# A change to a kernel

A Trainium2 kernel in Tile. Each change is traced through the code before it is run; then its result is given, and at the end why.

## The reference

~~~python
import math
import jax, jax.numpy as jnp
from jax import lax
import numpy as np
D_MODEL = 1024
BATCH = 1
SEQ = 2048
DEPTH = 1
HEAD_DIM = 64
ATTN_WIDTH = D_MODEL // 2
CONV_WIDTH = D_MODEL // 4
POOL_WIDTH = D_MODEL // 4
MIX_WIDTH = ATTN_WIDTH + CONV_WIDTH + POOL_WIDTH
N_Q_HEADS = ATTN_WIDTH // HEAD_DIM
N_KV_HEADS = 2
KV_WIDTH = N_KV_HEADS * HEAD_DIM
CONV_K = 3
POOL_WINDOWS = (2, 4, 8, 16)
POOL_GROUP = POOL_WIDTH // len(POOL_WINDOWS)
IN_WIDTH = ATTN_WIDTH + 2 * KV_WIDTH + 3 * CONV_WIDTH + POOL_WIDTH
D_FF = 4 * D_MODEL
WINDOW = 128
BLOCK = 128
N_BUCKETS = 32
MAX_DISTANCE = 128
EPS = 1e-6
NEG = -1e30
kernel_name = "hymba_style_conv_swa_pool_hybrid"
def rmsnorm(x, g):
    xf = x.astype(jnp.float32)
    y = xf * lax.rsqrt(jnp.mean(xf * xf, axis=-1, keepdims=True) + EPS)
    return (y * g.astype(jnp.float32)).astype(x.dtype)
def t5_causal_bucket(dist):
    n = jnp.maximum(dist, 0)
    max_exact = N_BUCKETS // 2
    nf = jnp.maximum(n, 1).astype(jnp.float32)
    large = max_exact + (jnp.log(nf / max_exact) / math.log(MAX_DISTANCE / max_exact)
                         * (N_BUCKETS - max_exact)).astype(jnp.int32)
    large = jnp.minimum(large, N_BUCKETS - 1)
    return jnp.where(n < max_exact, n, large)
def sliding_window_attention(q, k, v, sinks, rel_bias):
    B, S = q.shape[0], q.shape[1]
    nb = S // BLOCK
    G = N_Q_HEADS // N_KV_HEADS
    qb = q.reshape(B, nb, BLOCK, N_KV_HEADS, G, HEAD_DIM)
    kb = k.reshape(B, nb, BLOCK, N_KV_HEADS, HEAD_DIM)
    vb = v.reshape(B, nb, BLOCK, N_KV_HEADS, HEAD_DIM)
    pad = ((0, 0), (1, 0), (0, 0), (0, 0), (0, 0))
    k_band = jnp.concatenate([jnp.pad(kb, pad)[:, :-1], kb], axis=2)
    v_band = jnp.concatenate([jnp.pad(vb, pad)[:, :-1], vb], axis=2)
    scale = 1.0 / math.sqrt(HEAD_DIM)
    scores = jnp.einsum('bnqhgd,bnkhd->bnhgqk', qb, k_band).astype(jnp.float32) * scale
    qi = jnp.arange(BLOCK, dtype=jnp.int32)[:, None] + BLOCK
    kj = jnp.arange(2 * BLOCK, dtype=jnp.int32)[None, :]
    dist = qi - kj
    bias = rel_bias.astype(jnp.float32)[t5_causal_bucket(dist)]
    bias = jnp.transpose(bias, (2, 0, 1)).reshape(N_KV_HEADS, G, BLOCK, 2 * BLOCK)
    band_ok = (dist >= 0) & (dist < WINDOW)
    kpos = jnp.arange(nb, dtype=jnp.int32)[:, None] * BLOCK - BLOCK + kj
    valid = band_ok[None] & (kpos >= 0)[:, None, :]
    scores = jnp.where(valid[None, :, None, None], scores + bias, NEG)
    sink = sinks.astype(jnp.float32).reshape(1, 1, N_KV_HEADS, G, 1, 1)
    m = jnp.maximum(jnp.max(scores, axis=-1, keepdims=True), sink)
    p = jnp.exp(scores - m)
    denom = jnp.sum(p, axis=-1, keepdims=True) + jnp.exp(sink - m)
    probs = (p / denom).astype(v.dtype)
    out = jnp.einsum('bnhgqk,bnkhd->bnqhgd', probs, v_band)
    return out.reshape(B, S, ATTN_WIDTH)
def short_conv_mixer(b_gate, c_gate, hc, conv_w):
    u = c_gate * hc
    y = lax.conv_general_dilated(
        u, conv_w[:, None, :].astype(u.dtype), window_strides=(1,),
        padding=[(CONV_K - 1, 0)], dimension_numbers=('NWC', 'WIO', 'NWC'),
        feature_group_count=CONV_WIDTH)
    return b_gate * y
def multiscale_pool_mixer(p, pool_w, pool_scale):
    B, S = p.shape[0], p.shape[1]
    pf = p.astype(jnp.float32)
    cs = jnp.pad(jnp.cumsum(pf, axis=1), ((0, 0), (1, 0), (0, 0)))
    t = jnp.arange(S, dtype=jnp.int32)
    means = []
    for gi, w in enumerate(POOL_WINDOWS):
        csg = cs[:, :, gi * POOL_GROUP:(gi + 1) * POOL_GROUP]
        upper = csg[:, 1:]
        lower = jnp.pad(csg, ((0, 0), (w - 1, 0), (0, 0)))[:, :S]
        count = jnp.minimum(t + 1, w).astype(jnp.float32)[None, :, None]
        means.append((upper - lower) / count)
    pooled = jnp.concatenate(means, axis=-1) - pf
    pooled = pooled.reshape(B, S, len(POOL_WINDOWS), POOL_GROUP)
    mixed = jnp.einsum('bsgc,gcd->bsgd', pooled, pool_w.astype(jnp.float32)).reshape(B, S, POOL_WIDTH)
    return (mixed * pool_scale.astype(jnp.float32)).astype(p.dtype)
def setup_inputs(seed: int = 0) -> dict:
    key = jax.random.key(seed)
    ks = jax.random.split(key, 14)
    f32 = jnp.float32
    nrm = lambda k, shape, s: jax.random.normal(k, shape, f32) * s
    return {
        "x": nrm(ks[0], (BATCH, SEQ, D_MODEL), 1.0),
        "norm1": 1.0 + nrm(ks[1], (DEPTH, D_MODEL), 0.02),
        "w_in": nrm(ks[2], (DEPTH, D_MODEL, IN_WIDTH), D_MODEL ** -0.5),
        "conv_w": nrm(ks[3], (DEPTH, CONV_K, CONV_WIDTH), CONV_K ** -0.5),
        "sinks": nrm(ks[4], (DEPTH, N_Q_HEADS), 0.5),
        "pool_w": nrm(ks[5], (DEPTH, len(POOL_WINDOWS), POOL_GROUP, POOL_GROUP), POOL_GROUP ** -0.5),
        "pool_scale": 1.0 + nrm(ks[6], (DEPTH, POOL_WIDTH), 0.02),
        "w_out": nrm(ks[7], (DEPTH, MIX_WIDTH, D_MODEL), MIX_WIDTH ** -0.5),
        "norm2": 1.0 + nrm(ks[8], (DEPTH, D_MODEL), 0.02),
        "w1": nrm(ks[9], (DEPTH, D_MODEL, D_FF), D_MODEL ** -0.5),
        "w2": nrm(ks[10], (DEPTH, D_FF, D_MODEL), D_FF ** -0.5),
        "rel_bias": nrm(ks[11], (N_BUCKETS, N_Q_HEADS), 0.2),
        "final_norm": 1.0 + nrm(ks[12], (D_MODEL,), 0.02),
    }
def reference(x, norm1, w_in, conv_w, sinks, pool_w, pool_scale, w_out, norm2, w1, w2, rel_bias, final_norm):
    splits = np.cumsum([ATTN_WIDTH, KV_WIDTH, KV_WIDTH, CONV_WIDTH, CONV_WIDTH, CONV_WIDTH]).tolist()
    for l in range(DEPTH):
        h = rmsnorm(x, norm1[l])
        proj = h @ w_in[l]
        q, k, v, b_gate, c_gate, hc, p = jnp.split(proj, splits, axis=-1)
        attn_out = sliding_window_attention(q, k, v, sinks[l], rel_bias)
        conv_out = short_conv_mixer(b_gate, c_gate, hc, conv_w[l])
        pool_out = multiscale_pool_mixer(p, pool_w[l], pool_scale[l])
        mixed = jnp.concatenate([attn_out, conv_out, pool_out], axis=-1)
        x = x + mixed @ w_out[l]
        h2 = rmsnorm(x, norm2[l])
        x = x + jnp.square(jax.nn.relu(h2 @ w1[l])) @ w2[l]
    return rmsnorm(x, final_norm)
_drawn_inputs = setup_inputs
def setup_inputs(seed=0):
    import zlib
    import numpy as np
    out = dict(_drawn_inputs(seed))
    spreads = {}
    factors = {'norm1': 3.039,
     'sinks': 64.0,
     'pool_scale': 30.387,
     'norm2': 13.27,
     'rel_bias': 3.468,
     'final_norm': 8.313}
    for name, (base, spread) in spreads.items():
        noise = np.random.default_rng([zlib.crc32(name.encode()), seed]).standard_normal(out[name].shape)
        drawn = base * np.exp(spread * noise) if base else spread * noise
        out[name] = __import__('jax').numpy.asarray(drawn.astype(out[name].dtype))
    for name, factor in factors.items():
        out[name] = (out[name] * factor).astype(out[name].dtype)
    return out
~~~

## The kernel

This version passes the check below. Parts that the changes do not touch are left out, as marked.

~~~python
import math
from contextlib import ExitStack
import numpy as np
import concourse.bass as bass
import concourse.tile as tile
from concourse import mybir
from concourse._compat import with_exitstack
from concourse.masks import make_identity
F32 = mybir.dt.float32
F32R = mybir.dt.float32r
I32 = mybir.dt.int32
AF = mybir.ActivationFunctionType
ALU = mybir.AluOpType
AX = mybir.AxisListType
PSUM = bass.MemoryType.PSUM
DRAM = bass.MemoryType.DRAM
P = 128
D = 1024
KC = D // P
S = 2048
T = 512
NB = S // T
HD = 64
NH = 8
NKV = 2
DFF = 4096
NBUCKET = 32
MAXDIST = 128
WINDOW = 128
EPS = 1e-6
NEG = -1e30
# ... lines 32 to 37 stand in the diff
PIW = 32
PIC = 34
PSK = PIC + 32
NPAR = PSK + NH
IN_ORDER = (4, 0, 1, 5, 2, 3, 12, 13, 8, 10, 6, 9, 11, 7)
# ... lines 43 to 56 stand in the diff
def tile_trunk(
    ctx: ExitStack,
    tc: tile.TileContext,
    xT: bass.AP,
    win: bass.AP,
    wout: bass.AP,
    w1: bass.AP,
    w2: bass.AP,
# ... lines 65 to 68 left out
    outT: bass.AP,
):
    nc = tc.nc
    pe, act, dve, gp, sp = nc.tensor, nc.scalar, nc.vector, nc.gpsimd, nc.sync
    cst = ctx.enter_context(tc.tile_pool(name="cst", bufs=1, side="left"))
    wp = ctx.enter_context(tc.tile_pool(name="wp", bufs=2, side="left"))
    dr = ctx.enter_context(tc.tile_pool(name="dr", bufs=1, space=DRAM))
# ... lines 76 to 169 stand in the diff
        while len(parts) <= min(i + ahead, len(plan) - 1):
            w_split()
        flush()
        return parts[i]
    def flush():
        while late:
            late.pop(0)()
    def mm3(ps, hi, lo, xh, xl, first, last):
        pe.matmul(ps, hi, xh, start=first, stop=False)
        pe.matmul(ps, hi, xl, start=False, stop=False)
        pe.matmul(ps, lo, xh, start=False, stop=last)
    prm = cst.tile([P, NPAR], F32, name="prm")
    ident = cst.tile([P, P], F32, name="ident")
# ... lines 183 to 189 stand in the diff
    pB, sB = opened("pB", bufs=1, side="left")
    ps_mm, s1 = opened("ps_mm", bufs=3, space=PSUM)
    ps_sc, s2 = opened("ps_sc", bufs=1, space=PSUM)
    ps_tr, s3 = opened("ps_tr", bufs=2, space=PSUM)
    ps_av, s4 = opened("ps_av", bufs=1, space=PSUM)
    def tmp(name):
# ... lines 196 to 207 stand in the diff
        dve.tensor_scalar(
            out=y.bitcast(I32), in0=t.bitcast(I32), scalar1=-0.5, scalar2=1597463007.0,
            op0=ALU.mult, op1=ALU.add,
        )
        for it in range(3):
            dve.tensor_tensor(out=t, in0=y, in1=y, op=ALU.mult)
            dve.tensor_tensor(out=t, in0=t, in1=v, op=ALU.mult)
            dve.scalar_tensor_tensor(
                out=(r if it == 2 else y), in0=t, scalar=1.5, in1=y, op0=ALU.add, op1=ALU.mult
            )
    def row_store(r, a, t0, w, psp, tag, name, t):
        n = r.shape[-1]
        ps = psp.tile([P, T], F32, tag=tag, name=f"pr_{name}")
        pe.transpose(ps[:n, :P], r, ident)
        t = t[:n, :P]
        act.copy(t, ps[:n, :P])
        m, rest = w // P, w % P
        row = rows[a][:, t0 : t0 + w]
        def store():
            sp.dma_start(row[:, : m * P].rearrange("o (n u) -> (o n) u", n=m), t[:m])
            if rest:
                sp.dma_start(row[:, m * P :], t[m : m + 1, P - rest :])
        late.append(store)
    def row_load(out, a, t0):
        w = out.shape[-1]
        sp.dma_start(out, rows[a][:, t0 : t0 + w].to_broadcast([P, w]))
    def bcast(r, w, psp, tag, name):
        ps = psp.tile([P, T], F32, tag=tag, name=f"pbc_{name}")[:, :w]
        for j, o in enumerate(starts(w)):
            a = j * P - o
            pe.matmul(ps[:, j * P : o + P], r[:, j : j + 1].to_broadcast([P, P]), ident[:, a:], start=True, stop=True)
        return ps
    xr, xhl, rbs, nacc = {}, {}, {}, {}
    def norm_load(b, k):
        t = pA.tile([P, T], F32, tag="xr", name=f"xr{b}_{k}", bufs=KC)
        sp.dma_start(t, xT[k * P : (k + 1) * P, b * T : (b + 1) * T])
        xr[b, k] = t
    def norm_square(b, k, eng):
        if k == 0:
            nacc[b] = pB.tile([P, T], F32, tag="acc", name=f"acc{b}")
            act.activation(nacc[b], xr[b, k], AF.Square)
            return
        sq = tmp(f"sq{b}_{k}")
        act.activation(sq, xr[b, k], AF.Square)
        eng.tensor_tensor(out=nacc[b], in0=nacc[b], in1=sq, op=ALU.add)
# ... lines 253 to 259 stand in the diff
            act.copy(rbs[b], bcast(nr[b], T, ps_tr, "tr", f"n1_{b}"))
        else:
            row_load(rbs[b], "n1", b * T)
    def norm_apply(b, k):
        if k == 0:
            xhl[b] = (
                pA.tile([P, KC, T], F32R, tag="xh", name=f"xh{b}"), pA.tile([P, KC, T], F32R, tag="xl", name=f"xl{b}")
            )
        xh, xl = xhl[b]
        g = prm[:, PG1 + k : PG1 + k + 1]
        if b == 0:
            act.activation(xh[:, k], xr[b, k], AF.Copy, scale=g)
            dve.scalar_tensor_tensor(
                out=xl[:, k], in0=xr[b, k], scalar=g, in1=f32(xh[:, k]), op0=ALU.mult, op1=ALU.subtract
            )
            return
        hf = tmp(f"hf{b}_{k}")
        dve.scalar_tensor_tensor(out=hf, in0=xr[b, k], scalar=g, in1=rbs[b], op0=ALU.mult, op1=ALU.mult)
        act.copy(xh[:, k], hf)
        dve.tensor_tensor(out=xl[:, k], in0=hf, in1=f32(xh[:, k]), op=ALU.subtract)
    dve.memset(ones, 1.0 / D)
    warm = cst.tile([P, 1], F32, name="warm")
    act.dma_start(prm, par)
    act.activation(warm, ones, AF.Exp)
    for k in range(KC):
# ... lines 285 to 290 stand in the diff
            norm_apply(0, k)
        if k < 6:
            w_split(dve)
        if k >= 2:
            norm_square(0, k - 2, gp)
    bias = pA.tile([P, NH, 2 * P], F32, name="bias")
    def build_bias():
        oh = pA.tile([P, ELEN], F32, tag="pth", name="oh", bufs=3)
        rl = pA.tile([P, NH], F32, name="rl")
        gp.memset(oh, 0.0)
        gp.memset(rl, 1.0)
        sp.dma_start(oh[0 : NBUCKET + 1], oneh)
        sp.dma_start(rl[0:NBUCKET], rel)
        ps = ps_tr.tile([P, T], F32, tag="tr", name="pse")
# ... lines 305 to 323 left out
    VV = pA.tile([P, 5, NKV, P], F32R, name="VV")
# ... lines 325 to 331 left out
    def start_first(tiles):
        ws = [(w_next(0), w_next(0)) for _ in tiles]
        xh, xl = xhl[0]
        pss = [ps_mm.tile([P, T], F32, tag="mm", name=f"pj0_{i}") for i in tiles]
        for step in range(KC + 2 * len(tiles) - 2):
            for n, (w, ps) in enumerate(zip(ws, pss)):
                k = step - 2 * n
                if 0 <= k < KC:
                    hi, lo = w[k // HC]
                    mm3(ps, hi[:, k % HC], lo[:, k % HC], xh[:, k], xl[:, k], k == 0, k == KC - 1)
        first.update(zip(tiles, pss))
    def proj(b, i, mid=None, bank=None):
# ... lines 344 to 346 left out
        else:
            xh, xl = xhl[b]
            ps = ps_mm.tile([P, T], F32, tag="mm", name=f"pj{b}_{i}") if bank is None else bank
            for k in range(KC):
                if k % HC == 0:
                    hi, lo = w_next()
# ... lines 353 to 378 left out
    def do_v(b, ps):
# ... lines 380 to 384 left out
        pt = ps_tr.tile([P, T], F32, tag="tr", name=f"pvt{b}")
# ... lines 386 to 388 left out
        for g in range(NKV):
            hi, lo = VV[:, 1:5, g, g * HD : (g + 1) * HD], VV[:, 1:5, g, (1 - g) * HD : (2 - g) * HD]
# ... lines 391 to 437 left out
            ps = ps_tr.tile([P, T], F32, tag="tr", name=f"pt{b}_{j}_{g}_{kh}")
# ... lines 439 to 452 left out
    def att_out(b, j, g, av, eng):
# ... lines 454 to 458 left out
        hi = mxh[rows, 4:8, j * P : (j + 1) * P]
        lo = mxl[rows, 4:8, j * P : (j + 1) * P]
        act.copy(hi, o)
        eng.tensor_tensor(out=lo, in0=o, in1=f32(hi), op=ALU.subtract)
# ... lines 463 to 469 left out
        (dve if b else gp).tensor_tensor(out=uu[:, i, 2:], in0=ps, in1=ct[i], op=ALU.mult)
# ... lines 471 to 482 left out
        gp.tensor_tensor(out=mxl[:, 2 + i], in0=o, in1=f32(mxh[:, 2 + i]), op=ALU.subtract)
    def do_p(b, i, ps):
# ... lines 485 to 488 left out
        def add(o, src, rows, lo, sh, dst0=0):
            gp.tensor_tensor(
                out=o[rows, lo:], in0=src[rows, lo:], in1=src[rows, lo - sh : 16 + T - sh], op=ALU.add
            )
# ... lines 493 to 520 left out
        gp.tensor_tensor(out=ol, in0=o, in1=f32(oh), op=ALU.subtract)
# ... lines 522 to 524 left out
        ps = ps_tr.tile([P, T], F32, tag="tr", name=f"ppm{b}_{i}")
# ... lines 526 to 531 left out
    acc2 = {}
    def out_proj(b, c):
        xo = pB.tile([P, T], F32, tag="xo", name=f"xo{b}_{c}", bufs=2)
        ps = ps_mm.tile([P, T], F32, tag="mm", name=f"po{b}_{c}")
        for k in range(KC):
            if k % HC == 0:
                hi, lo = w_next()
            if k == 0:
                sp.dma_start(xo, xT[c * P : (c + 1) * P, b * T : (b + 1) * T])
            mm3(ps, hi[:, k % HC], lo[:, k % HC], mxh[:, k], mxl[:, k], k == 0, k == KC - 1)
        dve.tensor_tensor(out=xo, in0=ps, in1=xo, op=ALU.add)
        late.append(lambda: sp.dma_start(x1s[c][:, b * T : (b + 1) * T], xo))
        if c == 0:
            acc2[b] = cst.tile([P, TM], F32, tag="acc2", name=f"acc2_{b}")[:, :T]
            act.activation(acc2[b], xo, AF.Square)
        else:
            sq = tmp(f"sr{b}_{c}")
# ... lines 549 to 596 stand in the diff
    evac = {4: do_k, 5: do_v}
    for i in range(4):
        evac[i] = lambda b, ps, i=i: do_q(b, i, ps)
# ... lines 600 to 605 left out
    for b in range(NB):
        if b == 0:
            start_first(IN_ORDER[:3])
# ... lines 609 to 621 left out
        for n, i in enumerate(IN_ORDER[NPRE:]):
# ... lines 623 to 633 left out
            if 2 <= n < 10:
                att_out(*av, dve if n > 5 else gp)
# ... lines 636 to 639 left out
            elif n == 7:
                do_pool(b, 1)
                do_pmix(b, 0)
            elif n == 9:
                do_pmix(b, 1)
            if 2 <= n < 4 and b + 1 < NB:
                norm_square(b + 1, n - 2, gp)
# ... lines 647 to 652 stand in the diff
                    for k in range(2 + c * 6 // 2, 2 + (c + 1) * 6 // 2):
                        norm_square(b + 1, k, dve)
                elif c == 2:
                    norm_rstd(b + 1)
                elif c == 3:
                    row_store(nr[b + 1], "n1", (b + 1) * T, T, ps_tr, "tr", f"n1_{b + 1}", tmp(f"row1_{b}"))
                elif c == 4:
                    norm_bcast(b + 1)
                else:
                    for k in {5: (0, 1), 6: (2, 3, 4), 7: (5, 6, 7)}[c]:
                        norm_apply(b + 1, k)
            else:
# ... lines 665 to 882 stand in the diff
    oh = np.zeros((NBUCKET + 1, ELEN), np.float32)
    half = NBUCKET // 2
    for n in range(ELEN):
        dist = 2 * P - 1 - n
        if 0 <= dist < WINDOW:
            d = dist
            if dist >= half:
                d = half + int(math.log(dist / half) / math.log(MAXDIST / half) * (NBUCKET - half))
# ... lines 891 to 894 left out
def _params(norm1, norm2, final_norm, conv_w, pool_scale, sinks):
# ... lines 896 to 901 left out
    for i in range(2):
        for a in range(2):
            w = POOL_WINDOWS[2 * i + a]
            rows = slice(64 * a, 64 * a + 64)
# ... lines 906 to 908 left out
def _col_tiles(w):
    r, c = w.shape
    return w.reshape(r // P, P, c // P, P).transpose(2, 1, 0, 3).reshape(c // P, P, r)
_OUT = ("out_0_dram", (D, S), "float32")
def kernel(**inputs):
# ... lines 914 to 920 stand in the diff
    host = {
        "xT": a["x"][0].T,
# ... lines 923 to 929 stand in the diff
        "pw": a["pool_w"][0],
    }
    nc = _bacc.Bacc("TRN2", target_bir_lowering=False, num_devices=1)
    arrays, args = {}, []
    for name, v in host.items():
        v = np.ascontiguousarray(v)
        arrays[f"in_{name}_dram"] = v
        args.append(nc.dram_tensor(f"in_{name}_dram", v.shape, mybir.dt.from_np(v.dtype), kind="ExternalInput").ap())
    args.append(nc.dram_tensor(_OUT[0], _OUT[1], F32, kind="ExternalOutput").ap())
# ... lines 939 to 942 left out
~~~

## The check

Each version is built for the chip and then run in the instruction-level simulator with its race detector on. The run must end, and the outputs must be finite and agree with the reference within bounds. A version can fail by a data race, a semaphore race, a deadlock, NaN or inf, wrong values, a read of memory that it has not written, or a refusal by the build. The simulator fills memory that was never written with NaN and refuses most reads of bytes that still belong to an earlier tile. Tile gives a tile its slot at its first write; tiles of one tag take their slots in the order in which the code first writes them, while other ready work may be reordered; a deadlock over slots is found when the kernel is built. The race detector takes semaphore waits and drains, with what follows from them, as order. Queue order serves between TensorE's matmuls and transposes, except in the row-tile case below; on another engine it does not order a compute instruction's write after an earlier compute instruction's read, whatever the distance. It also counts as data races, when nothing orders them, two engines on one PSUM bank and 32-partition quadrant, reads included; two matmuls from different row tiles of one tiling mode into one bank and quadrant; and two Pool instructions in which different Q7 cores both read or both write the same 16 partitions, the cores being counted from each operand's start partition. A wait on an engine's compute instruction covers its earlier compute instructions. Most reads of SBUF or PSUM bytes last written under another tensor's name are refused, padding included.

## Change 1, to the kernel above

~~~diff
--- before.py
+++ after.py
@@ -32,6 +32,8 @@
 POOL_WINDOWS = (2, 4, 8, 16)
 ELEN = 384
 OPS = ("B11", "B21", "T2", "T3", "T1", "B22", "T4")
+OPS2 = ("B11", "T1", "T3", "T2", "B21", "B22", "T4")
+WITH = {"B11": "A11", "B21": "A12", "T2": "S2", "T3": "S3", "T1": "S1", "B22": "S4", "T4": "A22"}
 PG1, PG2, PGF = 0, 8, 16
 PCW = 24
 PPS = 30
@@ -43,14 +45,13 @@
 HC = KC // 2
 FPC = 4
 FCH = DFF // P // FPC
-PASSES = ((0, 704), (704, 704), (1408, 640))
+PASSES = ((0, 684), (684, 684), (1368, 680))
 TM = max(w for _, w in PASSES)
 TH = TM // 2
-TAIL = 256
-XX = 2
-RENEW = 3
-EARLY = (3, 3, 3)
-SQ = {(0, 1 + k) if k < 6 else (1, k - 6): k for k in range(KC)}
+RING, LEAD = 5, 4
+HID_POOL = ()
+ON_DVE = (1, 4)
+NQ = DFF // P // 2
 def f32(ap):
     return ap.bitcast(F32)
 @with_exitstack
@@ -76,94 +77,101 @@
     def opened(name, **kw):
         st = ExitStack()
         return st.enter_context(tc.tile_pool(name=name, reuse_waits="tile", **kw)), st
-    raw_src, plan, early = [], [], set()
-    def plan_tile(src, halves=(0, 1)):
-        for h in halves:
-            plan.append((len(raw_src), h))
+    raw_src, plan, late = [], [], []
+    def plan_load(src):
         raw_src.append(src)
+        return len(raw_src) - 1
+    def halves(t):
+        return t[:, : HC * P], t[:, HC * P :]
     for b in range(NB):
-        for c in IN_ORDER:
-            plan_tile(win[c])
-        for c in range(KC):
-            plan_tile(wout[c])
-    N1 = len(raw_src)
+        for t in [win[c] for c in IN_ORDER] + [wout[c] for c in range(KC)]:
+            plan += [(plan_load(h), None) for h in halves(t)]
+    N1 = len(plan)
+    ssum = {}
+    def plan_group(p, key, ops, t0, t1):
+        a = dict(zip(("A11", "A12", "A21", "A22"), halves(t0) + halves(t1)))
+        if p == 0:
+            order = [WITH[o] for o in ops]
+            names = ("A11", "A12", "A21", "A22") if order[1] == "A12" else ("A11", "A21", "A22", "A12")
+            at = {n: plan_load(a[n]) for n in names}
+            for o in ops:
+                ssum[key, WITH[o]] = dr.tile([P, HC * P], F32, name=f"ss_{key}_{o}") if WITH[o][0] == "S" else None
+                plan.append((at, (key, WITH[o])))
+        else:
+            for o in ops:
+                n = WITH[o]
+                plan.append((plan_load(a[n] if n[0] == "A" else ssum[key, n]), None))
     for p in range(len(PASSES)):
-        for q in range(FCH * FPC // 2):
-            r = len(raw_src)
-            raw_src += [w1[2 * q], w1[2 * q + 1]]
-            if q < EARLY[p]:
-                early.update(range(len(plan) + 1, len(plan) + 7, 2))
-            plan += [(r, 0), (r, 1), (r, "S2"), (r, "S3"), (r, "S1"), (r, "S4"), (r + 1, 1)]
-            if q >= 2 and q % 2 == 0:
-                for i in range(4):
-                    plan_tile(w2[q // 2 - 1, i])
-        for i in range(4):
-            plan_tile(w2[FCH - 1, i])
+        for c in range(FCH):
+            for q in (2 * c, 2 * c + 1):
+                plan_group(p, f"1_{q}", OPS, w1[2 * q], w1[2 * q + 1])
+            for g in range(2):
+                plan_group(p, f"2_{c}_{g}", OPS2, w2[c, g, 0], w2[c, g, 1])
     last_use = {}
     for j, (r, what) in enumerate(plan):
-        last_use[r] = j
+        if what is None:
+            last_use[r] = j
+        else:
+            key, n = what
+            for m in {"S2": ("A11",), "S1": (), "S3": ("A11", "A21"), "S4": ("A12",)}.get(n, (n,)):
+                last_use[r[m]] = j
     raws, parts, sums = [], [], {}
+    ring = {"raw": [], "raw2": []}
     pY = pH = None
-    RING, LEAD = 6, 4
-    NLAST = 2 * FPC - 2
-    def raw_slot(i):
-        if i < N1 + 2:
-            return "raw", i - 2
-        n = i - N1
-        return ("raw", i - 4) if n % 4 < 2 else ("raw2", i - 4 if n >= 6 else -1)
     def w_load():
         i = len(raws)
         if i == len(raw_src):
             return False
-        tag, before = raw_slot(i)
-        if before >= 0 and last_use[before] >= len(parts) or tag == "raw2" and pY is None:
-            return False
-        pool = wp if tag == "raw" else pY
-        t = pool.tile([P, D], F32, tag=tag, name=f"wr{i}", bufs=2)
-        for a in range(2 if i == 0 else 1):
-            o = slice(a * HC * P, (a + 1) * HC * P) if i == 0 else slice(0, D)
-            sp.dma_start(t[:, o], raw_src[i][:, o])
-        raws.append(t)
-        return True
-    def half(r, h):
-        return raws[r][:, h * HC * P : (h + 1) * HC * P]
-    def w_sum(name, a, b, op):
-        t = pH.tile([P, HC * P], F32, tag="ws", name=f"{name}_{len(parts)}", bufs=3)
+        for tag, n in (("raw", 4), ("raw2", 1)):
+            old = ring[tag]
+            if (tag == "raw" or pY) and (len(old) < n or last_use[old[-n]] < len(parts)):
+                t = (wp if tag == "raw" else pY).tile([P, HC * P], F32, tag=tag, name=f"wr{i}", bufs=n)
+                sp.dma_start(t, raw_src[i])
+                raws.append(t)
+                old.append(i)
+                return True
+        return False
+    def raw(i):
+        while len(raws) <= i:
+            assert w_load()
+        return raws[i]
+    def w_sum(name, a, b, op, out=None):
+        t = pH.tile([P, HC * P], F32, tag="ws", name=f"{name}_{len(parts)}", bufs=2) if out is None else out
         dve.tensor_tensor(out=t, in0=a, in1=b, op=op)
+        sums[name] = t
+    def w_src(r, what):
+        if what is None:
+            return raw(r)
+        key, n = what
+        if n[0] == "A":
+            return raw(r[n])
+        if "S1" not in sums:
+            w_sum("S1", raw(r["A21"]), raw(r["A22"]), ALU.add)
+        if n == "S2":
+            w_sum("S2", sums["S1"], raw(r["A11"]), ALU.subtract)
+        elif n == "S3":
+            w_sum("S3", raw(r["A11"]), raw(r["A21"]), ALU.subtract, raw(r["A21"]))
+        elif n == "S4":
+            w_sum("S4", raw(r["A12"]), sums["S2"], ALU.subtract, raw(r["A12"]))
+        t = sums[n]
+        late.append(lambda: sp.dma_start(ssum[key, n], t))
         return t
-    def w_src(r, what):
-        if what == 0 or what == 1:
-            return half(r, what)
-        if what == "S2":
-            sums["S1"] = w_sum("s1", half(r + 1, 0), half(r + 1, 1), ALU.add)
-            sums["S2"] = w_sum("s2", sums["S1"], half(r, 0), ALU.subtract)
-        elif what == "S3":
-            sums["S3"] = w_sum("s3", half(r, 0), half(r + 1, 0), ALU.subtract)
-        elif what == "S4":
-            return w_sum("s4", half(r, 1), sums["S2"], ALU.subtract)
-        return sums[what]
     def w_split(eng=None):
         j = len(parts)
         r, what = plan[j]
-        while len(raws) <= r + (what in ("S1", "S2", "S3", "S4")):
-            assert w_load()
         src = w_src(r, what).rearrange("p (k c) -> p k c", k=HC)
-        last = len(plan) - j
-        if last > NLAST:
-            hi = wp.tile([P, HC, P], F32R, tag="whi", name=f"wh{j}", bufs=RING)
-            lo = wp.tile([P, HC, P], F32R, tag="wlo", name=f"wl{j}", bufs=RING)
-        else:
-            hi = pH.tile([P, HC, P], F32R, tag=f"hh{OPS[last - 1]}", name=f"wh{j}")
-            lo = pH.tile([P, HC, P], F32R, tag=f"hl{OPS[last - 1]}", name=f"wl{j}")
+        if what and what[1] == WITH["T4"]:
+            sums.clear()
+        hi = wp.tile([P, HC, P], F32R, tag="whi", name=f"wh{j}", bufs=RING)
+        lo = wp.tile([P, HC, P], F32R, tag="wlo", name=f"wl{j}", bufs=RING)
         if eng is None:
-            eng = gp if r < N1 or j in early or raw_src[r].tensor.name == w2.tensor.name else dve
+            eng = gp if j < N1 or j % 7 not in ON_DVE else dve
         act.copy(hi, src)
         eng.tensor_tensor(out=lo, in0=src, in1=f32(hi), op=ALU.subtract)
         parts.append((hi, lo))
-        while len(raws) <= r + 3 and w_load():
+        while w_load():
             pass
     used = [0]
-    late = []
     def w_next(ahead=LEAD):
         i = used[0]
         used[0] += 1
@@ -183,7 +191,10 @@
     ones = cst.tile([P, 1], F32, name="ones")
     rstd2 = cst.tile([P, S // P], F32, name="rstd2")
     x1s = [dr.tile([P, S], F32, name=f"x1s_{k}") for k in range(KC)]
-    x2s = [dr.tile([P, S], F32, name=f"x2s_{k}") for k in range(KC)]
+    x2s = {
+        (p, o): dr.tile([P, HC, TH], F32, name=f"x2s_{p}_{o}") for p in range(1, len(PASSES)) for o in OPS
+    }
+    ysc = [dr.tile([P, S], F32, name=f"ysc_{k}") for k in range(KC)]
     esc = dr.tile([NH, P, ELEN], F32, name="esc")
     rows = {a: dr.tile([1, S], F32, name=f"row_{a}") for a in ("n1", "n2", "n3")}
     pA, sA = opened("pA", bufs=1, side="right")
@@ -196,12 +207,11 @@
         return pB.tile([P, T], F32, tag="tmp", name=name, bufs=4)
     def starts(w):
         return [min(o, w - P) for o in range(0, w, P)]
-    def rstd_of(accs, r, w, psp, tag, name):
+    def rstd_of(acc, r, offs, psp, tag, name):
         n = r.shape[-1]
         ps = psp.tile([P, T], F32, tag=tag, name=f"pst_{name}")
-        for j, o in enumerate(starts(w)):
-            for m, acc in enumerate(accs):
-                pe.matmul(ps[:, j : j + 1], acc[:, o : o + P], ones, start=(m == 0), stop=(m == len(accs) - 1))
+        for j, o in enumerate(offs):
+            pe.matmul(ps[:, j : j + 1], acc[:, o : o + P], ones, start=True, stop=True)
         v, y, t = [cst.tile([P, 6], F32, tag=f"n{a}", name=f"n{a}_{name}", bufs=2)[:, :n] for a in "vyt"]
         dve.tensor_scalar(out=t, in0=ps[:, :n], scalar1=EPS, scalar2=None, op0=ALU.add)
         dve.tensor_scalar(out=v, in0=ps[:, :n], scalar1=EPS, scalar2=-0.5, op0=ALU.add, op1=ALU.mult)
@@ -253,7 +263,7 @@
     nr = {}
     def norm_rstd(b):
         nr[b] = cst.tile([P, 4], F32, tag="nr", name=f"r1_{b}", bufs=2)
-        rstd_of([nacc[b]], nr[b], T, ps_tr, "tr", f"n1_{b}")
+        rstd_of(nacc[b], nr[b], starts(T), ps_tr, "tr", f"n1_{b}")
     def norm_bcast(b):
         rbs[b] = pB.tile([P, T], F32, tag="rb", name=f"rb{b}")
         if b == 0:
@@ -285,6 +295,8 @@
         norm_load(0, k)
         if k in (0, 2, 4):
             w_load()
+            if k < 4:
+                w_load()
     make_identity(nc, ident)
     for k in range(KC + 2):
         if k < KC:
@@ -549,48 +561,47 @@
             act.activation(sq, xo, AF.Square)
             gp.tensor_tensor(out=acc2[b], in0=acc2[b], in1=sq, op=ALU.add)
     rb2, hbs = {}, {}
+    pX = None
     def norm2_rstd(b, psp, tag):
-        rstd_of([acc2[b]], rstd2[:, 4 * b : 4 * b + 4], T, psp, tag, f"n2_{b}")
+        rstd_of(acc2[b], rstd2[:, 4 * b : 4 * b + 4], starts(T), psp, tag, f"n2_{b}")
     def norm2_row(b, psp, tag, t):
         row_store(rstd2[:, 4 * b : 4 * b + 4], "n2", b * T, T, psp, tag, f"n2_{b}", t)
     def norm2_bcast(p):
         t0, w = PASSES[p]
         rb2[p] = pH.tile([P, TM], F32, tag="rb", name=f"rb2_{p}")[:, :w]
         row_load(rb2[p], "n2", t0)
-    hf = {}
-    def norm2_read(p, m, src, name):
-        t0, w = PASSES[p]
-        t = pH.tile([P, TM], F32, tag="xx", name=f"{name}{p}_{m}", bufs=XX)[:, :w]
-        sp.dma_start(t, src[m][:, t0 : t0 + w])
-        return t
     def norm2_scale(p, m, t):
         dve.scalar_tensor_tensor(
             out=t, in0=t, scalar=prm[:, PG2 + m : PG2 + m + 1], in1=rb2[p], op0=ALU.mult, op1=ALU.mult
         )
-    def norm2_write(p, m, t):
+    def norm2_read(p, m, t):
         t0, w = PASSES[p]
-        late.append(lambda: sp.dma_start(x2s[m][:, t0 : t0 + w], t))
-    def norm2_load(p, k):
+        sp.dma_start(t, x1s[m][:, t0 : t0 + w])
+    def norm2_ops(p):
+        w = PASSES[p][1] // 2
+        hbs[p] = {
+            o: [pH.tile([P, HC, TH], F32R, tag=f"h{a}{o}", name=f"h{a}{o}_{p}")[:, :, :w] for a in "hl"] for o in OPS
+        }
+    def sub(out, a, b):
+        dve.tensor_tensor(out=out, in0=a, in1=b, op=ALU.subtract)
+    hf = {}
+    def norm2_first(k):
+        w = PASSES[0][1]
         for m in (k, k + HC):
-            if p:
-                hf[m] = norm2_read(p, m, x2s, "xn")
-            else:
-                hf[m] = norm2_read(p, m, x1s, "xx")
-                norm2_scale(p, m, hf[m])
-    def norm2_split(p, k):
-        w = PASSES[p][1] // 2
+            hf[m] = pX.tile([P, TM], F32, tag="xx", name=f"xx{m}", bufs=2)[:, :w]
+            norm2_read(0, m, hf[m])
+            norm2_scale(0, m, hf[m])
+    def norm2_split(k):
+        w = PASSES[0][1] // 2
         if k == 0:
-            hbs[p] = {
-                o: [pH.tile([P, HC, TH], F32R, tag=f"h{a}{o}", name=f"h{a}{o}_{p}")[:, :, :w] for a in "hl"] for o in OPS
-            }
+            norm2_ops(0)
         a, b = hf[k], hf[k + HC]
         blk = {"B11": a[:, :w], "B12": a[:, w:], "B21": b[:, :w], "B22": b[:, w:]}
         for name, x, y in (("T1", "B12", "B11"), ("T2", "B22", "T1"), ("T3", "B22", "B12"), ("T4", "B21", "T2")):
-            t = pH.tile([P, TH], F32, tag="tt", name=f"{name}_{p}_{k}", bufs=4)[:, :w]
-            dve.tensor_tensor(out=t, in0=blk[x], in1=blk[y], op=ALU.subtract)
-            blk[name] = t
+            blk[name] = pX.tile([P, TH], F32, tag="tt", name=f"{name}_{k}", bufs=4)[:, :w]
+            sub(blk[name], blk[x], blk[y])
         for i, o in enumerate(OPS):
-            hi, lo = hbs[p][o]
+            hi, lo = hbs[0][o]
             act.copy(hi[:, k], blk[o])
             (gp if i % 2 else dve).tensor_tensor(out=lo[:, k], in0=blk[o], in1=f32(hi[:, k]), op=ALU.subtract)
     units = [(j, g) for g in range(NKV) for j in range(4)]
@@ -647,6 +658,7 @@
         if b + 1 == NB:
             sA.close()
             pH, sH = opened("pH", bufs=1, side="right")
+            pX, sX = opened("pX", bufs=1, side="right")
         for c in range(KC):
             if b + 1 < NB:
                 if c < 2:
@@ -665,218 +677,264 @@
                 if c == 0:
                     norm2_bcast(0)
                 if 1 <= c <= HC:
-                    norm2_split(0, c - 1)
+                    norm2_split(c - 1)
                 if c < HC:
-                    norm2_load(0, c)
+                    norm2_first(c)
             out_proj(b, c)
     flush()
-    for st in (sB, s4, s3, s2, s1):
+    for st in (sX, sB, s4, s3, s2, s1):
         st.close()
     pY, sY = opened("pY", bufs=1, side="left")
     psb, t1 = opened("psb", bufs=4, space=PSUM)
     psc, t2 = opened("psc", bufs=2, space=PSUM)
     def um(name, w):
         return pY.tile([P, TH], F32, tag="u", name=name, bufs=8)[:, :w]
-    hid = {}
-    def prod(ws, hb, w, name):
-        ps = psb.tile([P, T], F32, tag="b", name=name)[:, :w]
-        for k in range(HC):
-            mm3(ps, ws[0][:, k], ws[1][:, k], hb[0][:, k], hb[1][:, k], k == 0, k == HC - 1)
-        return ps
-    def mlp1(p, q, hook=lambda i: None):
+    def vm(name, w=TM):
+        return pY.tile([P, TM], F32, tag="v", name=name, bufs=2)[:, :w]
+    def add(out, a, b, eng=dve):
+        eng.tensor_tensor(out=out, in0=b, in1=a, op=ALU.add)
+    def prod(ps, ws, blocks, hb):
+        for n, (k, m) in enumerate(blocks):
+            mm3(ps, ws[0][:, k], ws[1][:, k], hb[0][:, m], hb[1][:, m], n == 0, n == len(blocks) - 1)
+    hops = {}
+    def mlp1(p, q, hook):
         w = PASSES[p][1] // 2
-        hb = hbs[p]
-        th, tl = [
-            [pY.tile([P, TM], F32R, tag=f"t{a}", name=f"t{a}{p}_{q}_{f}", bufs=5) for f in range(2)] for a in "hl"
-        ]
-        hid[q] = (th, tl)
-        halves = slice(0, w), slice(w, 2 * w)
-        def add(out, a, ps):
-            dve.tensor_tensor(out=out, in0=ps, in1=a, op=ALU.add)
-        def hidden(c, f, n):
-            act.activation(c, c, AF.Relu)
-            act.activation(c, c, AF.Square)
-            hi, lo = th[f][:, halves[n]], tl[f][:, halves[n]]
-            act.copy(hi, c)
-            dve.tensor_tensor(out=lo, in0=c, in1=f32(hi), op=ALU.subtract)
-        ps = {o: None for o in OPS}
-        c11, u2, u3, c22 = [um(f"{a}_{p}_{q}", w) for a in ("c11", "u2", "u3", "c22")]
+        c, m = divmod(q, 2)
+        if m == 0:
+            hops[c] = {
+                o: [pY.tile([P, 2, TH], F32R, tag=f"o{a}{o}", name=f"o{a}{o}_{p}_{c}")[:, :, :w] for a in "hl"]
+                for o in OPS
+            }
+        def act2(t):
+            act.activation(t, t, AF.Relu)
+            act.activation(t, t, AF.Square)
+        def op(o, t):
+            hi, lo = hops[c][o]
+            act.copy(hi[:, m], t)
+            (gp if o in HID_POOL else dve).tensor_tensor(out=lo[:, m], in0=t, in1=f32(hi[:, m]), op=ALU.subtract)
+        ps = {}
+        c11, c12, c21, c22 = [um(f"{a}_{p}_{q}", w) for a in ("c11", "c12", "c21", "c22")]
         for i, o in enumerate(OPS):
-            b = ps[o] = prod(w_next(), hb[o], w, f"b{o}_{p}_{q}")
+            b = ps[o] = psb.tile([P, T], F32, tag="b", name=f"b{o}_{p}_{q}")[:, :w]
+            prod(b, w_next(), [(k, k) for k in range(HC)], hbs[p][o])
             if o == "B11":
                 act.copy(c11, b)
-            elif o == "B21":
-                pass
             elif o == "T2":
-                add(u2, c11, b)
+                add(c12, c11, b)
                 add(c11, c11, ps["B21"])
-                hidden(c11, 0, 0)
+                act2(c11)
+                op("B11", c11)
             elif o == "T3":
-                add(u3, u2, b)
+                add(c21, c12, b)
             elif o == "T1":
-                add(u2, u2, b)
-                add(c22, u3, b)
-                hidden(c22, 1, 1)
+                add(c12, c12, b)
+                add(c22, c21, b)
+                act2(c22)
+                op("B22", c22)
             elif o == "B22":
-                add(u2, u2, b)
-                hidden(u2, 0, 1)
-            else:
-                add(u3, u3, b)
-                hidden(u3, 1, 0)
+                add(c12, c12, b)
+                act2(c12)
+                sub(c11, c12, c11)
+                op("T1", c11)
+                sub(c12, c22, c12)
+                op("T3", c12)
+                sub(c22, c22, c11)
+                op("T2", c22)
+            elif o == "T4":
+                add(c21, c21, b)
+                act2(c21)
+                op("B21", c21)
+                sub(c21, c21, c22)
+                op("T4", c21)
             hook(i)
-    def mlp2(p, c, y, after=lambda k: None, ws=None, toks=None):
+    ys = {}
+    def y_tiles(p):
+        w = PASSES[p][1] // 2
+        for j in range(HC):
+            for o in OPS:
+                ys[p, j, o] = pY.tile([P, TH], F32, tag=f"y{o}{j}", name=f"y{o}_{p}_{j}")[:, :w]
+    def y_load(p, j):
+        t0, w = PASSES[p]
+        h = w // 2
+        for o, k, a in (("B21", 2 * j, 0), ("B22", 2 * j, h), ("T4", 2 * j + 1, 0), ("T3", 2 * j + 1, h)):
+            sp.dma_start(ys[p, j, o], x1s[k][:, t0 + a : t0 + a + h])
+    def y_fix(p, j):
+        sub(ys[p, j, "T4"], ys[p, j, "T4"], ys[p, j, "T3"])
+    def y_end(p, j, o, done):
+        y = {n: ys[p, j, n] for n in OPS}
+        if o == "T2":
+            add(y["T2"], y["B11"], y["T2"])
+            add(y["T3"], y["T2"], y["T3"])
+            add(y["T2"], y["T2"], y["T1"])
+            add(y["T1"], y["T3"], y["T1"])
+            done(2 * j + 1, 1, y["T1"])
+        elif o == "B21":
+            add(y["B21"], y["B11"], y["B21"])
+            done(2 * j, 0, y["B21"])
+        elif o == "B22":
+            add(y["B22"], y["T2"], y["B22"])
+            done(2 * j, 1, y["B22"])
+        elif o == "T4":
+            add(y["T4"], y["T3"], y["T4"])
+            done(2 * j + 1, 0, y["T4"])
+    def mlp2(p, c, done, after=lambda n: None):
+        w = PASSES[p][1] // 2
+        for g in range(2):
+            for i, o in enumerate(OPS2):
+                ws = w_next()
+                for n in range(2):
+                    j = 2 * g + n
+                    y = ys[p, j, o]
+                    ps = psc.tile([P, T], F32, tag=f"c{n}", name=f"o{p}_{c}_{j}_{o}")[:, :w]
+                    prod(ps, ws, [(2 * n + m, m) for m in range(2)], hops[c][o])
+                    if c == 0 and o in ("B11", "T1", "T2"):
+                        act.copy(y, ps)
+                    else:
+                        add(y, y, ps)
+                    if c == FCH - 1:
+                        y_end(p, j, o, done)
+                after(7 * g + i)
+    def norm2_blocks(p, k, step, t={}):
         w = PASSES[p][1]
-        for k in range(KC):
-            hi, lo = w_next() if ws is None else ws[k]
-            for n, o in enumerate([slice(0, w // 2), slice(w // 2, w)] if toks is None else [toks]):
-                ps = psc.tile([P, T], F32, tag=f"c{n if toks is None else k % 2}", name=f"o{p}_{c}_{k}_{n}")
-                ps = ps[:, : o.stop - o.start]
-                for f in range(FPC):
-                    th, tl = hid[2 * c + f // 2]
-                    mm3(ps, hi[:, f], lo[:, f], th[f % 2][:, o], tl[f % 2][:, o], f == 0, f == FPC - 1)
-                dve.tensor_tensor(out=y[k][:, o], in0=ps, in1=y[k][:, o], op=ALU.add)
-            after(k)
+        h = w // 2
+        def put(o, x):
+            late.append(lambda: sp.dma_start(x2s[p, o][:, k, :h], x))
+        if step == 0:
+            for m in (0, 1):
+                t[m] = vm(f"xx{p}_{k}_{m}", w)
+                norm2_read(p, k + m * HC, t[m])
+            return
+        b11, b12, b21, b22 = [t[m][:, a : a + h] for m in (0, 1) for a in (0, h)]
+        if step == 1:
+            for m in (0, 1):
+                norm2_scale(p, k + m * HC, t[m])
+            put("B11", b11)
+            put("B21", b21)
+            put("B22", b22)
+        else:
+            sub(b11, b12, b11)
+            put("T1", b11)
+            sub(b12, b22, b12)
+            put("T3", b12)
+            sub(b22, b22, b11)
+            put("T2", b22)
+            sub(b21, b21, b22)
+            put("T4", b21)
+    def norm2_take(p, o):
+        w = PASSES[p][1] // 2
+        if o == OPS[0]:
+            norm2_ops(p)
+        hi, lo = hbs[p][o]
+        t = vm(f"xv{p}_{o}", 2 * w).rearrange("p (k t) -> p k t", k=2)
+        sp.dma_start(t, x2s[p, o][:, 0:2, :w])
+        act.copy(hi[:, 0:2], t)
+        gp.tensor_tensor(out=lo[:, 0:2], in0=t, in1=f32(hi[:, 0:2]), op=ALU.subtract)
+        for k in (2, 3):
+            t = um(f"xu{p}_{o}_{k}", w)
+            sp.dma_start(t, x2s[p, o][:, k, :w])
+            act.copy(hi[:, k], t)
+            sub(lo[:, k], t, f32(hi[:, k]))
     acc3, r3, rb3 = {}, {}, {}
-    def pieces(w):
-        n = -(-w // TH)
-        return [slice(i * w // n, (i + 1) * w // n) for i in range(n)]
-    def final_square(t0, w, k, yk, eng=gp):
+    def final_acc(p):
+        acc3[p] = cst.tile([P, TM], F32, tag="acc2", name=f"acc3_{p}")[:, : PASSES[p][1]]
+    def final_read(p, k):
+        t0, w = PASSES[p]
+        t = vm(f"yf{p}_{k}", w)
+        sp.dma_start(t, ysc[k][:, t0 : t0 + w])
+        return t
+    def final_square(p, k, t):
         if k == 0:
-            acc3[t0] = [cst.tile([P, TM], F32, tag="acc2", name=f"acc3_{t0}")[:, :w]]
-        for i, o in enumerate(pieces(w)):
-            a = acc3[t0][0][:, o]
-            if k == 0:
-                act.activation(a, yk[:, o], AF.Square)
-                continue
-            sq = um(f"sf{t0}_{k}_{i}", o.stop - o.start)
-            act.activation(sq, yk[:, o], AF.Square)
-            eng.tensor_tensor(out=a, in0=a, in1=sq, op=ALU.add)
-    def final_rstd(t0, w):
-        r3[t0] = cst.tile([P, 6], F32, tag="nr3", name=f"r3_{t0}", bufs=2)[:, : len(starts(w))]
-        rstd_of(acc3[t0], r3[t0], w, psb, "b", f"n3_{t0}")
-    def final_row(t0, w):
-        row_store(r3[t0], "n3", t0, w, psb, "b", f"n3_{t0}", um(f"row3_{t0}", P))
-    def final_load(t0, w):
-        rb3[t0] = pH.tile([P, TM], F32, tag="rb", name=f"rb3_{t0}")[:, :w]
-        row_load(rb3[t0], "n3", t0)
-    def final_bcast(t0, w):
-        rb3[t0] = bcast(r3[t0], w, psb, "b", f"n3_{t0}")
-    def final_store(t0, k, o, t, eng):
-        eng.dma_start(outT[k * P : (k + 1) * P, t0 + o.start : t0 + o.stop], t)
-    def final_apply(t0, w, k, yk):
-        for i, o in enumerate(pieces(w)):
-            t = um(f"of{t0}_{k}_{i}", o.stop - o.start)
-            dve.scalar_tensor_tensor(
-                out=t, in0=yk[:, o], scalar=prm[:, PGF + k : PGF + k + 1], in1=rb3[t0][:, o],
-                op0=ALU.mult, op1=ALU.mult,
-            )
-            late.append(lambda o=o, t=t: final_store(t0, k, o, t, sp))
-    def y_load(p, k):
+            final_acc(p)
+            act.activation(acc3[p], t, AF.Square)
+        else:
+            act.activation(t, t, AF.Square)
+            add(acc3[p], acc3[p], t, gp)
+    def final_rstd(p, offs):
+        r3[p] = cst.tile([P, 6], F32, tag="nr3", name=f"r3_{p}", bufs=2)[:, : len(offs)]
+        rstd_of(acc3[p], r3[p], offs, psb, "b", f"n3_{p}")
+    def final_row(p):
         t0, w = PASSES[p]
-        t = pY.tile([P, TM], F32, tag=f"y{k}", name=f"y{p}_{k}")[:, :w]
-        sp.dma_start(t, x1s[k][:, t0 : t0 + w])
-        return t
-    NQ = FCH * FPC // 2
-    ys = {}
-    def renew(p, k):
-        final_apply(*PASSES[p - 1], k, ys[p - 1][k])
-        late.append(lambda: ys[p].append(y_load(p, k)))
+        row_store(r3[p], "n3", t0, w, psb, "b", f"n3_{p}", vm(f"row3_{p}"))
+    def final_load(p):
+        t0, w = PASSES[p]
+        rb3[p] = pH.tile([P, TM], F32, tag="rb", name=f"rb3_{p}")[:, :w]
+        row_load(rb3[p], "n3", t0)
+    def final_mul(k, t, rb):
+        dve.scalar_tensor_tensor(
+            out=t, in0=t, scalar=prm[:, PGF + k : PGF + k + 1], in1=rb, op0=ALU.mult, op1=ALU.mult
+        )
+    def final_store(k, t0, t):
+        late.append(lambda: sp.dma_start(outT[k * P : (k + 1) * P, t0 : t0 + t.shape[-1]], t))
+    def final_apply(p, k, t):
+        final_mul(k, t, rb3[p])
+        final_store(k, PASSES[p][0], t)
+    def side_work(p):
+        ev = {}
+        def on(q, i, f, *a):
+            ev.setdefault((q + i // 7, i % 7), []).append(lambda: f(*a))
+        for j in range(HC):
+            on(0, 3 + 2 * j, y_load, p, j)
+            on(1, 5, y_fix, p, j)
+        if p == 0:
+            on(0, 2, norm2_rstd, NB - 1, psc, "c0")
+            on(1, 6, lambda: norm2_row(NB - 1, psc, "c0", vm("row2")))
+        else:
+            d, ts = p - 1, {}
+            def read(k):
+                ts[k] = final_read(d, k)
+            for k in range(KC):
+                q, i = 1 + k // 2, 3 * (k % 2)
+                on(q, i, read, k)
+                on(q, i + 2, lambda k=k: final_square(d, k, ts[k]))
+                on(q + 5, i, read, k)
+                on(q + 5, i + 2, lambda k=k: final_apply(d, k, ts[k]))
+            on(5, 0, lambda: final_rstd(d, starts(PASSES[d][1])))
+            on(5, 3, final_row, d)
+            on(5, 6, final_load, d)
+        if p + 1 < len(PASSES):
+            on(10, 0, norm2_bcast, p + 1)
+            for k in range(HC):
+                on(10 + k, 1, norm2_blocks, p + 1, k, 0)
+                on(10 + k, 3, norm2_blocks, p + 1, k, 1)
+                on(10 + k, 6, norm2_blocks, p + 1, k, 2)
+        return ev
     for p, (t0, w) in enumerate(PASSES):
         lastp = p == len(PASSES) - 1
-        ys.setdefault(p, [])
-        ahead = {}
-        def hook(i, p=p, lastp=lastp):
-            at = q, i
-            if p == 0:
-                if at == (0, 3):
-                    norm2_rstd(NB - 1, psc, "c0")
-                elif 1 <= q < 3:
-                    if len(ys[0]) < KC:
-                        ys[0].append(y_load(0, len(ys[0])))
-                if at == (1, 6):
-                    norm2_row(NB - 1, psc, "c0", um("row2", P))
+        y_tiles(p)
+        ev = side_work(p)
+        def hook(i):
+            for f in ev.get((q, i), ()):
+                f()
+        def done(k, n, t):
+            h = PASSES[p][1] // 2
+            if lastp:
+                a = acc3[p][:, n * h : (n + 1) * h]
+                if (k, n) in ((1, 1), (0, 0)):
+                    act.activation(a, t, AF.Square)
+                else:
+                    sq = um(f"sq_{k}_{n}", h)
+                    act.activation(sq, t, AF.Square)
+                    add(a, a, sq, dve if k > 3 else gp)
             else:
-                done = PASSES[p - 1]
-                k = SQ.get(at)
-                if k is not None:
-                    final_square(*done, k, ys[p - 1][k])
-                elif at == (1, 6):
-                    final_rstd(*done)
-                elif at == (2, 1):
-                    final_row(*done)
-                elif at == (2, 4):
-                    final_load(*done)
-            if not lastp:
-                if at == (4, 0):
-                    norm2_bcast(p + 1)
-                elif 5 <= q < 5 + KC:
-                    m = q - 5
-                    if i == 0:
-                        ahead[m] = norm2_read(p + 1, m, x1s, "xx")
-                    elif i == 4:
-                        norm2_scale(p + 1, m, ahead[m])
-                        norm2_write(p + 1, m, ahead[m])
+                late.append(lambda: sp.dma_start(ysc[k][:, t0 + n * h : t0 + (n + 1) * h], t))
         for q in range(NQ):
             mlp1(p, q, hook)
-            if q >= 2 and q % 2 == 0:
-                if p and q == 2:
-                    for k in range(RENEW):
-                        renew(p, k)
-                    mlp2(p, 0, ys[p], lambda k: renew(p, k + RENEW) if k + RENEW < KC else None)
-                else:
-                    mlp2(p, q // 2 - 1, ys[p])
-        if not lastp:
-            def after(k):
-                if k % 2 == 1:
-                    norm2_load(p + 1, k // 2 + 1) if k < 7 else None
-                else:
-                    norm2_split(p + 1, k // 2)
-            norm2_load(p + 1, 0)
-            mlp2(p, FCH - 1, ys[p], after)
-    ws = [w_next(0) for _ in range(KC)]
-    h = w - TAIL
-    def on_pool(m):
-        return m > 1
-    def after_first(k):
-        yk = ys[p][k][:, :h]
-        final_square(t0, h, k, yk, gp if k < 3 else dve)
-        if on_pool(k):
-            act.activation(yk, yk, AF.Copy, scale=prm[:, PGF + k : PGF + k + 1])
-    mlp2(p, FCH - 1, ys[p], after_first, ws, slice(0, h))
-    def final_mul(t, w, k, yk, pool=False):
-        if pool:
-            gp.tensor_tensor(out=yk, in0=yk, in1=rb3[t], op=ALU.mult)
-        else:
-            dve.scalar_tensor_tensor(
-                out=yk, in0=yk, scalar=prm[:, PGF + k : PGF + k + 1], in1=rb3[t], op0=ALU.mult, op1=ALU.mult
-            )
-        late.append(lambda: final_store(t, k, slice(0, w), yk, sp))
-    def after_last(k):
-        final_square(t0 + h, TAIL, k, ys[p][k][:, h:], gp if k < 4 else dve)
-        if k == 0:
-            final_rstd(t0, h)
-        elif k == 1:
-            final_bcast(t0, h)
-            rb = pH.tile([P, TM], F32, tag="rb", name="rb3")[:, :h]
-            act.copy(rb, rb3[t0])
-            rb3[t0] = rb
-        m = {2: 2, 2+1: 4, 2+2: 6, 2+3: 8}.get(k, 0)
-        for m in range(max(m - 2, 0), m):
-            final_mul(t0, h, m, ys[p][m][:, :h], on_pool(m))
-        flush()
-    mlp2(p, FCH - 1, ys[p], after_last, ws, slice(h, w))
+            if q == NQ - 1 and lastp:
+                final_acc(p)
+            if q % 2:
+                take = q == NQ - 1 and not lastp
+                mlp2(p, q // 2, done, lambda n: norm2_take(p + 1, OPS[n // 2]) if take and n % 2 == 0 else None)
     flush()
-    final_rstd(t0 + h, TAIL)
-    final_bcast(t0 + h, TAIL)
-    for k in range(KC):
-        if k % 2 == 0:
-            o = (wp, pY)[k // 2 % 2].tile([P, D], F32, tag=("raw", "raw2")[k // 2 % 2], name=f"out_{k}", bufs=2)[:, : 2 * TAIL].rearrange("p (c t) -> p c t", c=2)
-        dve.scalar_tensor_tensor(
-            out=o[:, k % 2], in0=ys[p][k][:, h:], scalar=prm[:, PGF + k : PGF + k + 1], in1=rb3[t0 + h],
-            op0=ALU.mult, op1=ALU.mult,
-        )
-        if k % 2:
-            sp.dma_start(outT[(k - 1) * P : (k + 1) * P, t0 + h : t0 + w].rearrange("(c p) t -> p c t", c=2), o)
+    h = w // 2
+    offs = starts(h)
+    final_rstd(p, offs + [h + o for o in offs])
+    for n in range(2):
+        rb = bcast(r3[p][:, n * len(offs) : (n + 1) * len(offs)], h, psb, "b", f"n3_{n}")
+        for k in range(KC):
+            t = ys[p, k // 2, (("B21", "B22"), ("T4", "T1"))[k % 2][n]]
+            final_mul(k, t, rb)
+            final_store(k, t0 + n * h, t)
+            flush()
     for st in (t2, t1, sY, sH):
         st.close()
 def _one_hot():
@@ -914,7 +972,7 @@
     import concourse.bacc as _bacc
     from concourse.bass_utils import run_bass_kernel_spmd as _run
     a = {k: np.asarray(v) for k, v in inputs.items()}
-    w2 = a["w2"][0].reshape(FCH, FPC, P, 4, 2, P).transpose(0, 3, 2, 4, 1, 5)
+    w2 = a["w2"][0].reshape(FCH, 2, 2, P, 2, 2, 2, P).transpose(0, 4, 6, 3, 2, 5, 1, 7)
     wo = a["w_out"][0]
     heads = wo[: NH * HD].reshape(NKV, NH // NKV, HD, D).transpose(1, 0, 2, 3).reshape(-1, D)
     wo = np.concatenate([wo[NH * HD + 2 * P :], wo[NH * HD : NH * HD + 2 * P], heads])
@@ -923,7 +981,7 @@
         "win": _col_tiles(a["w_in"][0]),
         "wout": _col_tiles(wo),
         "w1": _col_tiles(a["w1"][0]),
-        "w2": w2.reshape(FCH, 4, P, D),
+        "w2": w2.reshape(FCH, 2, 2, P, D),
         "par": _params(a["norm1"], a["norm2"], a["final_norm"], a["conv_w"], a["pool_scale"], a["sinks"]),
         "rel": a["rel_bias"],
         "oneh": _one_hot(),
~~~

### Trace

1. Inventory in diff order.
 - Constants: `OPS2` and `WITH` are new. `PASSES` becomes 684/684/680, so TM=684 and TH=342. RING=5, LEAD=4.
 - Weight plan: half-tile loads, tags `raw` (4) and `raw2` (1), tag `ws` (2). DRAM tiles `ss_*` hold the sums S1 to S4 after pass 0, stored through `late`.
 - `x2s` is keyed by (pass, operand). `ysc` holds the finished MLP columns in DRAM.
 - `rstd_of` takes one accumulator and an offset list.
 - First-pass normalisation moves to pool `pX` (`xx`, `tt`).
 - `mlp1` writes the operand tiles `oh*`/`ol*`. `mlp2` becomes a seven-product scheme over `ys` tiles (`y{o}{j}`), with `y_end` and `done`.
 - `side_work` schedules loads, norms and outputs. The pass loop and tail are rewritten, and the host reorders `w2`.

2. Algebra of `mlp1`. U2=P1+P6 goes to c12 and P1+P2 to c11. c21=U2+P7, c12 gains P5 then P3, c22=U3+P5, and c21 gains P4. T4 is B21-T2, so its product is added. The operand updates give c11=c12-c11=T1, c12=c22-c12=T3, c22=c22-T1=T2 and c21=c21-T2=T4. Each `op` reads its block before the block is overwritten. Values agree.

3. Algebra of `mlp2`. The host transpose gives axes (c, g, column parity, P, f parity, n, m, P). `halves` therefore cuts by f parity, and block 2n+m matches `(2 * n + m, m)`. `hops[c][o][:, m]` holds f=2m for the first K half and f=2m+1 for the second. Output tile 4g+2n+parity equals 2j+parity.
 In `y_end`, with `T3` seeded by x22 and `T4` by x21-x22: T1 ends as U3+P5+x22, B21 as P1+P2+x11, B22 as U4+P3+x12, and T4 as U3+x22+P4+x21-x22. All four are right. `y_load` runs at (0,3), (0,5), (1,0), (1,2) and `y_fix` at (1,5), before the first `mlp2` at q=1. No value fault here.

4. PSUM. psb takes 4 banks and psc two tags of 2, eight in all. Widths 342 and 340 fit one bank. For the tail, `starts(340)` is 0, 128, 212, which makes six columns of `r3`. `bcast` uses a=44 for the last one: 84 columns into 256:340. Consistent.

5. SBUF in the MLP phase, bytes per partition, sizes rounded to 32.
 - pY: u 11008, v 5504, o 14*2752=38528, y 28*1376=38528, raw2 2048; 95616.
 - pH: rb 2752, ws 4096, h 14*5472=76608; 83456.
 - wp: 4*2048+10*2048=28672. Printed cst tiles: about 4032.
 - Sum 211776 against about 212,800 (the Trainium skill's SBUF page gives about 208 KiB usable). It fits by about 1,000; left-out cst tiles cannot be counted.

6. Weight ring. Does an in-place sum lose its slot too early? S4 is written into `raw(r["A12"])` and its store appended to `late`. `while w_load()` in the same `w_split` may then create the tile that takes the A12 slot, and the store comes after it in the code at `flush()`. The new tile's first write needs the old tile's release, which includes the store. The store needs only the DVE sum, not the new load, and ready work may be taken ahead. No cycle follows from the printed lines.
 S3 in A21 has the same shape. The `ss_*` stores bind `key`, `n`, `t` as locals of `w_src`, so each goes to its own tile, and pass 1 reads them long afterwards.

7. Delayed stores. `late` runs only at `flush()`, so each lambda's free names matter. `put` uses k, h and p, locals of one call of `norm2_blocks`, and its own parameters o and x. `final_store` uses its own parameters. `out_proj` uses its locals. Those close.
 `done` holds `late.append(lambda: sp.dma_start(ysc[k][:, t0 + n * h : t0 + (n + 1) * h], t))`. Here k, n, t and h are locals of `done`, but `t0` belongs to `for p, (t0, w) in enumerate(PASSES)`. The lambda looks it up when it is run.

8. Is any such lambda run after `t0` moves? Middle case, pass 0, last chunk, g=0, o="T2": the next `w_next()` flushes while t0=0, so columns 342:684 are written as intended.
 Last case, g=1, i=6, o="T4": `w_next()` comes before the n loop. Then j=2 appends (k=5, n=0) and j=3 appends (k=7, n=0). `after(13)` is odd and does nothing. `mlp2` returns, q=15 was the last trip, and the loop body has no flush after it; the printed `flush()` stands outside the pass loop.
 The next trip sets p=1, t0=684. `y_tiles(1)` and `side_work(1)` only build tiles and lambdas. `mlp1(1, 0, hook)` then calls `w_next()`, which flushes. Both stores run with t0=684 and h=342, and write `ysc[5][:, 684:1026]` and `ysc[7][:, 684:1026]`.

9. Who writes `ysc[5][:, 0:342]`? Only `done` writes `ysc`. For k=5, n=0 it is called once per non-last pass: pass 0 landed at 684, and pass 1's store is flushed with t0=1368. Columns 0:342 of `ysc[5]` and `ysc[7]` have no writer.
 The reader is `final_read(0, 5)` in pass 1, at q=3, i=3: `sp.dma_start(t, ysc[k][:, t0 : t0 + w])` with its own t0=0 and w=684. It takes bytes never written, on every schedule. They would then reach `final_square`, the `acc3` sum, and the output.

10. Other places. `norm2_take` writes `hbs` tiles of the next pass after the last `mlp1` of this pass, whose matmuls are earlier accessors. `x2s` puts are flushed by the `w_next` calls of q=10 to 15 before `norm2_take`. The last pass does not use `ysc`; its squares start at (1,1) and (0,0), each half's first call. GpSimd additions here use SBUF only. Nothing earlier than step 9 shows.

11. Weighing. The certain fault is the late-bound `t0`: two half-width blocks of `ysc` stay unwritten and are read in pass 1. The first event is expected to be the read of never-written DRAM. NaN in the outputs is the same fault seen later; the slot question of step 6 and the thin SBUF margin are only possible.

Verdict before the run: it reads memory that it has not written, or goes out of bounds (chance of passing: 4 in 100).

### Result

The version produced NaN or inf.

~~~text
NonfiniteError: ysc_5_222 has 43776 nan elements, 50%
~~~

## Trying a fix

Steps 7 to 9 found this fault. The message names `ysc_5_222`; its 43776 elements are 128 × 342, half of the 128 × 684 that `final_read` takes. A repair can fix the pass's `t0` when `done` is called, before the store is deferred.

~~~diff
--- before.py
+++ after.py
@@ -907,5 +907,5 @@
                 f()
         def done(k, n, t):
-            h = PASSES[p][1] // 2
+            t0, h = PASSES[p][0], PASSES[p][1] // 2
             if lastp:
                 a = acc3[p][:, n * h : (n + 1) * h]
~~~

`t0` becomes a local of `done`, so each deferred store keeps its own pass's column, whichever `w_next` flushes it. The stores of `ysc[5]` and `ysc[7]` then land at 0 and 684, and every column read later has a writer. No tile, byte or instruction is added, so space totals and slots stay as built. The remaining risk is a fault in the last pass or the tail that the NaN stopped short; their sums and offsets agree on the printed lines. Chance of passing: 88 in 100.

The patched version passed the check.

The patched version passes, which confirms that the deferred address was the only fault the check met; it was not run on a chip. The patch cures it: `t0` is taken when `done` is called, the stores stay deferred, and no order or overlap is given up. The last pass and the tail, which the forecast left open, passed too. The code shows no other place to mend.

## Why change 1 failed

The deciding rule is Python's: a lambda looks up a free name when it runs, so a name of the enclosing loop has its later value by then. The rule is seen in the code; the NaN fill is the simulator's. Before the change, `norm2_write` and `final_apply` took `t0` from their own call, which fixed it.

A chip would be harmed (not run). The misdirected DMA is in the program, so `final_square` and `final_apply` would use whatever HBM holds in the unwritten columns. Pass 2 would also read pass 0's values in 684:1026 of both tensors, since pass 1's own blocks go to 1368:1710.

The trace in hindsight. The cause was reached: steps 8 and 9 decided it and hold. The trace expected a report of a never-written read; the message reports the unwritten half as NaN at that read. `ysc[7]` is read later, at q=4, i=3, so `ysc[5]` coming first also fits.

One statement in step 10 is false: "The last pass does not use `ysc`". It does not write it, but `side_work(2)` has d=1, so `final_read(1, k)` reads `ysc[k][:, 684:1368]`, where the stale blocks of `ysc[5]` and `ysc[7]` would be taken; the trace missed that second effect of the same fault.

Step 5's sum could not count left-out cst tiles, and step 6 left the slot order of the in-place sums open. The patched version keeps the plan and tile sizes, so its pass settles both the build's space and that slot doubt.

To carry over. When a change defers a store through a lambda flushed by later calls, list each free name and check whether an enclosing loop rebinds it before the flush, above all for the last items appended in a trip.
